# A change to a kernel

A Trainium2 kernel in Tile. Each change is traced through the code before it is run; then its result is given, and at the end why.

## The inputs

From the reference program:

~~~python
D_MODEL = 1024
BATCH = 1
SEQ = 256
DEPTH = 2
CHUNK = 64
HEAD_DIM = 64
NORM_EPS = 1e-6
D_RWKV = D_MODEL // 2
N_RWKV_HEADS = D_RWKV // HEAD_DIM
D_CONV = D_MODEL // 2
CONV_WIDTH = 31
LORA_DECAY = 64
LORA_ICLR = 64
LORA_GATE = 128
GN_EPS = 1e-5 * HEAD_DIM
CONV_LN_EPS = 1e-5
COLS_RWKV = 3 * D_RWKV + LORA_DECAY + LORA_ICLR + LORA_GATE
COLS_A = COLS_RWKV + 2 * D_CONV
N_FOX_HEADS = D_MODEL // HEAD_DIM
D_FOX = N_FOX_HEADS * HEAD_DIM
COLS_C = 4 * D_FOX + N_FOX_HEADS
Q_BLOCK = 128
D_FF = 2816
N_A_LAYERS = (DEPTH + 1) // 2
N_C_LAYERS = DEPTH // 2
kernel_name = "hybrid_rwkv7_conformer_fox_macaron"
_drawn_inputs = setup_inputs
def setup_inputs(seed: int = 0) -> dict:
    key = jax.random.key(seed)
    ks = list(jax.random.split(key, 40))
    def nrm(i, shape, scale):
        return scale * jax.random.normal(ks[i], shape, jnp.float32)
    def uni(i, shape, lo, hi):
        return jax.random.uniform(ks[i], shape, jnp.float32, minval=lo, maxval=hi)
    na, nc = N_A_LAYERS, N_C_LAYERS
    return {
        "x": nrm(0, (BATCH, SEQ, D_MODEL), 1.0),
        "norm_gains": 1.0 + nrm(1, (DEPTH, 6, D_MODEL), 0.02),
        "ffn_w_gate": nrm(2, (DEPTH, 2, D_MODEL, D_FF), D_MODEL ** -0.5),
        "ffn_w_up": nrm(3, (DEPTH, 2, D_MODEL, D_FF), D_MODEL ** -0.5),
        "ffn_w_down": nrm(4, (DEPTH, 2, D_FF, D_MODEL), D_FF ** -0.5),
        "a_w_in": nrm(5, (na, D_MODEL, COLS_A), D_MODEL ** -0.5),
        "a_shift_mu": uni(6, (na, COLS_RWKV), 0.0, 1.0),
        "a_decay_up": nrm(7, (na, LORA_DECAY, D_RWKV), 0.1),
        "a_decay_base": uni(8, (na, D_RWKV), -6.0, 1.0),
        "a_iclr_up": nrm(9, (na, LORA_ICLR, D_RWKV), 0.5 * LORA_ICLR ** -0.5),
        "a_iclr_base": nrm(10, (na, D_RWKV), 0.5),
        "a_gate_up": nrm(11, (na, LORA_GATE, D_RWKV), LORA_GATE ** -0.5),
        "a_k_k": 0.85 + nrm(12, (na, D_RWKV), 0.05),
        "a_k_a": 1.0 + nrm(13, (na, D_RWKV), 0.05),
        "a_r_k": nrm(14, (na, N_RWKV_HEADS, HEAD_DIM), 0.1),
        "a_lnx_g": 1.0 + nrm(15, (na, D_RWKV), 0.02),
        "a_lnx_b": nrm(16, (na, D_RWKV), 0.02),
        "b_conv_w": nrm(17, (na, CONV_WIDTH, D_CONV), CONV_WIDTH ** -0.5),
        "b_conv_b": nrm(18, (na, D_CONV), 0.02),
        "b_ln_g": 1.0 + nrm(19, (na, D_CONV), 0.02),
        "b_ln_b": nrm(20, (na, D_CONV), 0.02),
        "ab_w_out": nrm(21, (na, D_RWKV + D_CONV, D_MODEL), (D_RWKV + D_CONV) ** -0.5),
        "c_w_in": nrm(22, (nc, D_MODEL, COLS_C), D_MODEL ** -0.5),
        "c_forget_bias": 2.0 + nrm(23, (nc, N_FOX_HEADS), 0.5),
        "c_q_norm_g": 1.0 + nrm(24, (nc, HEAD_DIM), 0.02),
        "c_k_norm_g": 1.0 + nrm(25, (nc, HEAD_DIM), 0.02),
        "c_w_out": nrm(26, (nc, D_FOX, D_MODEL), D_FOX ** -0.5),
    }
def setup_inputs(seed=0):
    import zlib
    import numpy as np
    out = dict(_drawn_inputs(seed))
    spreads = {}
    factors = {'a_lnx_g': 5.08,
     'a_lnx_b': 4.491,
     'b_ln_g': 3.653,
     'b_ln_b': 3.789,
     'c_q_norm_g': 7.135,
     'c_k_norm_g': 7.916}
    for name, (base, spread) in spreads.items():
        noise = np.random.default_rng([zlib.crc32(name.encode()), seed]).standard_normal(out[name].shape)
        drawn = base * np.exp(spread * noise) if base else spread * noise
        out[name] = __import__('jax').numpy.asarray(drawn.astype(out[name].dtype))
    for name, factor in factors.items():
        out[name] = (out[name] * factor).astype(out[name].dtype)
    return out
~~~

## The kernel

This version passes the check below. Parts that the changes do not touch are left out, as marked.

~~~python
import numpy as np
import concourse.bass as bass
import concourse.tile as tile
from concourse import mybir
F32 = mybir.dt.float32
F32R = mybir.dt.float32r
BF16 = mybir.dt.bfloat16
AF = mybir.ActivationFunctionType
ALU = mybir.AluOpType
PSUM = bass.MemoryType.PSUM
P = 128
D = 1024
NB = 11
NPAGE = 28
NSMALL = 8
AX = mybir.AxisListType
NORM_EPS = 1e-6
class Stream:
    def __init__(self, kr, raws, ahead):
        self.kr, self.raws, self.ahead = kr, raws, ahead
        self.plan, self.tiles = [], []
        self.where, self.pages = {}, []
        self.first = {}
    def add(self, key, ap, cols):
        i = len(self.plan)
        n = ap.shape[1] // 1024
        self.plan.append(ap)
        self.where.setdefault(key, [])
        for g in range(n):
            self.where[key].append(len(self.pages))
            self.pages.append([i, g, cols, None])
    def load(self, n):
        kr = self.kr
        while len(self.tiles) < min(n, len(self.plan)):
            ap = self.plan[len(self.tiles)]
            raw = self.raws.tile([P, 2048], F32, name="raw")
            kr.nc.sync.dma_start(out=raw[:, 0:ap.shape[1]], in_=ap)
            self.tiles.append(raw)
    def page(self, n):
        pg = self.pages[n]
        if pg[3] is None:
            kr = self.kr
            i, g, cols, _ = pg
            self.load(i + 1 + self.ahead)
            raw = self.tiles[i][:, g * 1024:(g + 1) * 1024]
            hi, lo = kr.page(F32R, "whi"), kr.page(F32R, "wlo")
            kr.split(hi, lo, raw)
            pg[3] = tuple(z.rearrange("p (k f) -> p k f", f=cols) for z in (hi, lo))
        return pg[3]
    def upto(self, key):
        for n in range(max(self.where[key]) + 1):
            self.page(n)
    def get(self, key):
        return [self.page(n) for n in self.where[key]]
class Kernel:
    def __init__(self, tc, a, stages):
        self.tc, self.nc, self.a, self.stages = tc, tc.nc, a, stages
    def split(self, hi, lo, raw):
        self.nc.scalar.copy(out=hi, in_=raw)
        self.nc.vector.tensor_tensor(out=lo, in0=raw, in1=hi.bitcast(F32), op=ALU.subtract)
    def page(self, dtype=F32, name="pg"):
        return self.pg.tile([P, 1024], dtype, name=name, tag="pg")
    def bank(self, tag, bufs=1):
        return self.ps.tile([P, 512], F32, name=tag, bufs=bufs)
    def pow_half(self, out, v, n):
        self.nc.gpsimd.tensor_tensor(out=out, in0=v, in1=self.mhalf[:, :n], op=ALU.pow)
    def rstd_row(self, ss, name):
        v = self.s.tile([P, 1], F32, name=name + "v")
        self.nc.vector.tensor_scalar(out=v, in0=ss, scalar1=1.0 / D, scalar2=NORM_EPS, op0=ALU.mult, op1=ALU.add)
        r = self.s.tile([P, 1], F32, name=name + "r")
        self.pow_half(r, v, 1)
        return r
    def post(self, t, acc, gpost, half):
        nc = self.nc
        f = self.s.tile([P, D], F32, name="f", bufs=1)
        junk = self.s.tile([P, D], BF16, name="junk", tag="junk", bufs=1)[:, 0:512]
        ss = self.s.tile([P, 2], F32, name="ss")
# ... lines 78 to 81 left out
        s1 = self.s.tile([P, 1], F32, name="s1")
        nc.vector.tensor_tensor(out=s1, in0=ss[:, 0:1], in1=ss[:, 1:2], op=ALU.add)
        r = self.rstd_row(s1, "post")
        if half != 1.0:
            r2 = self.s.tile([P, 1], F32, name="post2")
# ... lines 87 to 92 left out
    def pre(self, t, j):
        nc = self.nc
        x = self.x[t]
        ts = slice(t * P, (t + 1) * P)
# ... lines 97 to 106 left out
        junk = self.s.tile([P, D], BF16, name="junk2", tag="junk", bufs=1)
        ss = self.s.tile([P, 1], F32, name="ss2")
        nc.scalar.activation(junk, x, AF.Square, accum_out=ss)
        return self.rstd_row(ss, "pre")
    def gain(self, j, k):
        return self.sp[:, 8 * j + k:8 * j + k + 1]
    def gpost(self, j):
        j = "0A13C4".index(str(j))
        g = self.s.tile([P, D], F32, name="gp", bufs=1)
        self.nc.sync.dma_start(out=g, in_=self.a["gpost"][j:j + 1, :].broadcast_to([P, D]))
        return g
    def passes(self, hi, lo, whi, wlo):
        return ((hi, whi), (hi, wlo), (lo, whi))
    def ffn(self, j, rstd, nxt, then):
        nc, a, W = self.nc, self.a, self.w
        units = [(0, 0), (1, 0), (0, 1), (1, 1)]
        units += [(b, t) for b in range(2, NB - 2) for t in range(2)]
        units += [(NB - 2, 0), (NB - 1, 0), (NB - 2, 1), (NB - 1, 1)]
        out = {}
        H, HT = {}, {}
        accs = [[self.bank(f"acc{t}{c}") for c in range(2)] for t in range(2)]
        gp = self.gpost(j)
        def gu(b, t):
            W.upto(("g", j, b))
            ps = self.bank("gu", 2)
            G = W.get(("g", j, b))
# ... lines 133 to 144 left out
        def tr(b, t):
            ps = self.bank("tr", 2)
            h = H.pop((b, t))
            for k in range(2):
                nc.tensor.transpose(out=ps[:, k * P:(k + 1) * P], in_=h[:, k * P:(k + 1) * P], identity=self.ident)
            ht = self.temp([2, 256], F32R)
            hh, hl = ht[:, 0, :], ht[:, 1, :]
            self.split(hh, hl, ps[:, 0:256])
            HT[b, t] = hh, hl
        def down(b, t):
            hh, hl = HT.pop((b, t))
# ... lines 156 to 170 left out
        for i in range(n + 2):
# ... lines 172 to 177 left out
            if i + 3 < n:
                W.upto(("g", j, units[i + 3][0]))
            elif then:
                W.upto(then.pop(0))
        return out
    def temp(self, shape, dtype=F32, name="sm"):
        n = int(np.prod(shape))
        t = self.hp.tile([P, 512], dtype, name=name, tag="sm", bufs=NSMALL)
        v = t[:, 0:n]
        if len(shape) > 1:
            v = v.rearrange("p (a b) -> p a b", b=shape[-1])
        return v
    def abank(self):
        self.turn = (self.turn + 1) % 4
        return self.bank(("acc00", "acc01", "acc10", "acc11")[self.turn])
    def xunit(self, key, t):
        ps = self.bank("gu", 2)
        G = self.w.get(key)
        n = 0
        for k in range(8):
            hi, lo = G[k // 2]
            xh, xl = (z[:, k, t * P:(t + 1) * P] for z in (self.xth, self.xtl))
            for l, r in self.passes(xh, xl, hi, lo):
                self.nc.tensor.matmul(ps, lhsT=l, rhs=r[:, k % 2], start=n == 0, stop=n == 23)
                n += 1
        return ps
    def wunit(self, key, groups):
        ps = self.bank("gu", 2)
        G = self.w.get(key)
        for j, g in enumerate(groups):
            n = 0
            for k in range(8):
                kp = 8 // len(G)
                hi, lo = (z[:, k % kp, g * P:(g + 1) * P] for z in G[k // kp])
                xh, xl = self.xth[:, k, :], self.xtl[:, k, :]
                for l, r in ((hi, xh), (lo, xh), (hi, xl)):
                    self.nc.tensor.matmul(ps[:, j * 256:(j + 1) * 256], lhsT=l, rhs=r, start=n == 0, stop=n == 23)
                    n += 1
        return ps[:, 0:256 * len(groups)].rearrange("p (g t) -> p g t", t=256)
    def outproj(self, j, key, y, gp, nxt):
        out = {}
        accs = [[self.bank(f"acc{t}{c}") for c in range(2)] for t in range(2)]
        ks = (4, 5, 6, 7, 0, 1, 2, 3) if key == "ao" else range(8)
        G = [self.w.get((key, k // 4))[k % 4] for k in range(8)]
        for t in range(2):
            for k in ks:
                hi, lo = G[k]
                yh, yl = y(k, t)
                for n, (l, r) in enumerate(self.passes(yh, yl, hi, lo)):
                    for c in range(2):
                        self.nc.tensor.matmul(accs[t][c], lhsT=l, rhs=r[:, 0, c * 512:(c + 1) * 512],
                                              start=k == ks[0] and n == 0, stop=k == ks[7] and n == 2)
            self.post(t, accs[t], gp, 1.0)
            if nxt is not None:
                out[t] = self.pre(t, nxt)
        return out
    def across(self, rstd):
        nc = self.nc
        rb = self.hp.tile([P, 256], F32, name="rb", bufs=1)
        for t in range(2):
            dg = self.temp([P])
            nc.vector.tensor_scalar(out=dg, in0=self.ident, scalar1=rstd[t], scalar2=None, op0=ALU.mult)
            ps = self.bank("tr", 2)
            nc.tensor.matmul(ps[:, 0:P], lhsT=self.ones, rhs=dg, start=True, stop=True)
            nc.scalar.copy(out=rb[:, t * P:(t + 1) * P], in_=ps[:, 0:P])
        return rb
    def mixer_c(self, j, rstd, nxt, then):
        nc, W, a = self.nc, self.w, self.a
        gp = self.gpost(j)
        qt, kt, gt, yh, yl = {}, {}, {}, {}, {}
        rho2 = {}
        for t in range(2):
            rho2[t] = self.s.tile([P, 1], F32, name=f"rho{t}")
            nc.vector.scalar_tensor_tensor(out=rho2[t], in0=rstd[t], scalar=1.0 / 64, in1=rstd[t], op0=ALU.mult, op1=ALU.mult)
        def norm_unit(name, c, t):
            dst = qt if name == "q" else kt
            if c not in dst:
                dst[c] = self.page().rearrange("p (g t) -> p g t", t=256)
            ps = self.xunit((name, c), t)
            sq = self.temp([8, 64])
            nc.scalar.activation(sq, ps.rearrange("p (h d) -> p h d", d=64), AF.Square)
            ss = self.s.tile([P, 8], F32, name="ss8")
            nc.vector.tensor_reduce(out=ss, in_=sq, axis=AX.X, op=ALU.add)
            v8 = self.s.tile([P, 8], F32, name="v8")
            nc.vector.tensor_scalar(out=v8, in0=ss, scalar1=rho2[t], scalar2=NORM_EPS, op0=ALU.mult, op1=ALU.add)
            r8 = self.s.tile([P, 8], F32, name="r8")
            self.pow_half(r8, v8, 8)
            f8 = self.s.tile([P, 8], F32, name="f8")
            nc.vector.tensor_scalar(out=f8, in0=r8, scalar1=rstd[t], scalar2=0.125 if name == "q" else 1.0, op0=ALU.mult, op1=ALU.mult)
            qn = self.temp([8, 64])
            nc.vector.tensor_tensor(out=qn, in0=ps.rearrange("p (h d) -> p h d", d=64), in1=f8.unsqueeze(2).broadcast_to([P, 8, 64]), op=ALU.mult)
            qn = qn.rearrange("p h d -> p (h d)")
            tp = self.bank("tr", 2)
            for g in range(4):
                nc.tensor.transpose(out=tp[:, g * P:(g + 1) * P], in_=qn[:, g * P:(g + 1) * P], identity=self.ident)
            gain = self.par("qg" if name == "q" else "kg")
            nc.scalar.activation(dst[c][:, :, t * P:(t + 1) * P], tp.rearrange("p (g t) -> p g t", t=P), AF.Copy, scale=gain)
        def v_unit(c, t):
            ps = self.xunit(("v", c), t)
            nc.scalar.activation(v[t][:, c * 512:(c + 1) * 512], ps, AF.Copy, scale=rstd[t])
        def gate_unit(c, h):
            if c not in gt:
                gt[c] = self.page().rearrange("p (g t) -> p g t", t=256)
            ps = self.wunit(("gate", c), (2 * h, 2 * h + 1))
            z = self.temp([2, 256])
            nc.vector.tensor_tensor(out=z, in0=ps, in1=rb.unsqueeze(1).broadcast_to([P, 2, 256]), op=ALU.mult)
            nc.scalar.activation(gt[c][:, 2 * h:2 * h + 2, :], z, AF.Sigmoid)
        def forget():
            ps = self.bank("tr", 2)[0:16, 0:256]
            n = 0
            for k in range(8):
                for l, r in ((fhi, self.xth), (flo, self.xth), (fhi, self.xtl)):
                    nc.tensor.matmul(ps, lhsT=l[:, k, :], rhs=r[:, k, :], start=n == 0, stop=n == 23)
                    n += 1
            z, e, l = (self.temp([256])[0:16] for _ in range(3))
            nc.vector.tensor_tensor(out=z, in0=ps, in1=rb[0:16, :], op=ALU.mult)
            nc.vector.tensor_scalar(out=z, in0=z, scalar1=self.par("fb")[0:16], scalar2=None, op0=ALU.add)
            nc.scalar.activation(e, z, AF.Abs)
            nc.scalar.activation(e, e, AF.Exp, scale=-1.0)
            nc.scalar.activation(l, e, AF.Ln, bias=1.0)
            nc.vector.scalar_tensor_tensor(out=z, in0=z, scalar=0.0, in1=l, op0=ALU.min, op1=ALU.subtract)
            cum = self.temp([256])[0:16]
            nc.vector.tensor_tensor_scan(out=cum, data0=z, data1=self.zeros[0:16, :], initial=0.0, op0=ALU.add, op1=ALU.add)
            nc.vector.tensor_scalar(out=cum, in0=cum, scalar1=-1.0, scalar2=None, op0=ALU.mult)
            flat = self.tc.dram_tile([4, 1024], F32, name="cumd")
            nc.sync.dma_start(out=flat.rearrange("a (h t) -> (a h) t", t=256), in_=cum)
            cb = []
            for q in range(4):
                pg = self.page()
                nc.sync.dma_start(out=pg, in_=flat[q:q + 1, :].broadcast_to([P, 1024]))
                cb.append(pg.rearrange("p (h t) -> p h t", t=256))
            for q in range(4):
                if q % 2 == 0:
                    cbm.append(self.page().rearrange("p (h t) -> p h t", t=P))
                m4 = self.causal.unsqueeze(1).broadcast_to([P, 4, P])
                nc.gpsimd.tensor_tensor(out=cbm[-1][:, 4 * (q % 2):4 * (q % 2) + 4, :], in0=cb[q][:, :, 0:P], in1=m4, op=ALU.add)
                nc.gpsimd.tensor_tensor(out=cb[q][:, :, P:256], in0=cb[q][:, :, P:256], in1=m4, op=ALU.add)
            return cb
        def pair(c, g):
            pts = []
            for hh in range(2):
                h, b = 8 * c + 2 * g + hh, 64 * hh
                q, k = qt[c][b:b + 64, g, :], kt[c][b:b + 64, g, :]
                ps = self.abank()
                nc.tensor.matmul(ps[:, 0:P], lhsT=q[:, 0:P], rhs=k[:, 0:P], start=True, stop=True)
                nc.tensor.matmul(ps[:, P:384], lhsT=q[:, P:256], rhs=k, start=True, stop=True)
                s = self.temp([384])
                m = self.s.tile([P, 2], F32, name="m", bufs=4)
                for t, sl, bias in ((0, slice(0, P), cbm[h // 8][:, h % 8, :]), (1, slice(P, 384), cb[h // 4][:, h % 4, :])):
                    nc.vector.tensor_tensor_reduce(out=s[:, sl], in0=ps[:, sl], in1=bias, op0=ALU.add, op1=ALU.max, scale=1.0, scalar=-3e38,
                                                   accum_out=m[:, t:t + 1])
                nm = self.s.tile([P, 2], F32, name="nm", bufs=4)
                nc.vector.tensor_scalar(out=nm, in0=m, scalar1=-1.0, scalar2=None, op0=ALU.mult)
                den = self.s.tile([P, 2], F32, name="den", bufs=4)
                for t, sl in ((0, slice(0, P)), (1, slice(P, 384))):
                    nc.scalar.activation(s[:, sl], s[:, sl], AF.Exp, bias=nm[:, t:t + 1], accum_out=den[:, t:t + 1])
                rd = self.s.tile([P, 2], F32, name="rd", bufs=4)
                nc.vector.reciprocal(out=rd, in_=den)
                for t, sl in ((0, slice(0, P)), (1, slice(P, 384))):
                    nc.gpsimd.tensor_scalar(out=s[:, sl], in0=s[:, sl], scalar1=rd[:, t:t + 1], scalar2=None, op0=ALU.mult)
                tp = self.bank("tr", 2)
                for i in range(3):
                    nc.tensor.transpose(out=tp[:, i * P:(i + 1) * P], in_=s[:, i * P:(i + 1) * P], identity=self.ident)
                pt = self.temp([384])
                if hh:
                    nc.scalar.copy(out=pt, in_=tp[:, 0:384])
                else:
                    nc.vector.tensor_copy(out=pt, in_=tp[:, 0:384])
                pts.append((h, b, pt))
            po = self.abank()
            for h, b, pt in pts:
                nc.tensor.matmul(po[b:b + 64, 0:256], lhsT=v[0][:, h * 64:h * 64 + 64], rhs=pt[:, 0:256], start=True, stop=False, skip_group_check=True)
                nc.tensor.matmul(po[b:b + 64, P:256], lhsT=v[1][:, h * 64:h * 64 + 64], rhs=pt[:, 256:384], start=False, stop=True, skip_group_check=True)
            y = self.temp([256])
            nc.vector.tensor_tensor(out=y, in0=po[:, 0:256], in1=gt[c][:, g, :], op=ALU.mult)
            if c not in yh:
                yh[c], yl[c] = (self.page(F32R).rearrange("p (g t) -> p g t", t=256) for _ in range(2))
            self.split(yh[c][:, g, :], yl[c][:, g, :], y)
        cbm = []
        W.upto(("k", 0))
        norm_unit("q", 0, 0)
        norm_unit("k", 0, 0)
        fraw = self.temp([8, 16])
        nc.sync.dma_start(out=fraw, in_=a["cf"])
        fhi, flo = self.temp([8, 16], F32R), self.temp([8, 16], F32R)
        self.split(fhi, flo, fraw)
        rb = self.across(rstd)
        cb = forget()
        norm_unit("q", 0, 1)
        norm_unit("k", 0, 1)
        v = [self.page(), self.page()]
        W.upto(("v", 0))
        v_unit(0, 0)
        v_unit(0, 1)
        W.upto(("gate", 0))
        gate_unit(0, 0)
        gate_unit(0, 1)
        W.upto(("q", 1))
        for i, (name, t) in enumerate((("q", 0), ("q", 1), ("k", 0), ("k", 1))):
            if t == 0:
                W.upto((name, 1))
            norm_unit(name, 1, t)
            pair(0, i)
        W.upto(("v", 1))
        for t in range(2):
            v_unit(1, t)
        W.upto(("gate", 1))
        gate_unit(1, 0)
        gate_unit(1, 1)
        W.upto(("co", 1))
        for g in range(4):
            pair(1, g)
        for key in then:
            W.upto(key)
        return self.outproj(j, "co", lambda k, t: tuple(z[k // 4][:, k % 4, t * P:(t + 1) * P] for z in (yh, yl)), gp, nxt)
    def mixer_a(self, j, rstd, nxt, then):
        nc, W, a, s = self.nc, self.w, self.a, self.s
        V = nc.vector
        gp = self.gpost(j)
        half = lambda pg: pg.rearrange("p (t f) -> p t f", t=2)
        grp = lambda pg: pg.rearrange("p (g t) -> p g t", t=256)
        par = self.par
        DEC = float(np.exp(-0.5))
        def mm(out, lhsT, rhs, start=True, stop=True):
            nc.tensor.matmul(out, lhsT=lhsT, rhs=rhs, start=start, stop=stop, skip_group_check=True)
        rows = half(self.page())
        nc.sync.dma_start(out=rows[:, 0, :], in_=a["arow"][0:1, :].broadcast_to([P, 512]))
        nc.sync.dma_start(out=rows[:, 1, :], in_=a["arow"][1:2, :].broadcast_to([P, 512]))
        lnb = self.temp([512])
        nc.sync.dma_start(out=lnb, in_=a["arow"][2:3, :].broadcast_to([P, 512]))
        lups = half(self.page())
        nc.sync.dma_start(out=lups, in_=a["alup"])
        selr = s.tile([P, 4, 2], F32, name="selr", bufs=1)
        for g in range(4):
            V.tensor_scalar(out=selr[:, g, :], in0=self.sel, scalar1=par("rk", g), scalar2=None, op0=ALU.mult)
        oka = s.tile([P, 4], F32, name="oka", bufs=1)
# ... lines 414 to 432 left out
        def shifted(dst, ps, mu):
            n, d = self.temp([2, 256]), self.temp([2, 256])
            V.tensor_tensor(out=n, in0=ps, in1=rb.unsqueeze(1).broadcast_to([P, 2, 256]), op=ALU.mult)
            nc.gpsimd.tensor_tensor(out=d[:, :, 1:256], in0=n[:, :, 0:255], in1=n[:, :, 1:256], op=ALU.subtract)
            nc.gpsimd.tensor_scalar(out=d[:, :, 0:1], in0=n[:, :, 0:1], scalar1=-1.0, scalar2=None, op0=ALU.mult)
            for i in range(2):
                V.scalar_tensor_tensor(out=dst[:, i, :], in0=d[:, i, :], scalar=mu(i), in1=n[:, i, :], op0=ALU.mult, op1=ALU.add)
        W.upto(("alora",))
        lora = self.temp([2, 256])
        shifted(lora, self.wunit(("alora",), (0, 1)), lambda i: par("mul", i))
        W.upto(("ak",))
        nc.scalar.activation(lora[0:64, 0, :], lora[0:64, 0, :], AF.Tanh)
        nc.scalar.activation(lora[:, 1, :], lora[:, 1, :], AF.Sigmoid)
        sg, ic = grp(self.page()), grp(self.page())
        for dst, b, bias in ((sg, 0, "db"), (ic, 64, "ib")):
# ... lines 448 to 453 left out
        gg = half(self.page())
# ... lines 455 to 467 left out
        nc.scalar.activation(epx, epx, AF.Exp, scale=-DEC)
        ep = self.page()
        nc.scalar.activation(ep, dc, AF.Exp, scale=-DEC)
        en = dc
        nc.scalar.activation(en, dc, AF.Exp, scale=DEC)
# ... lines 473 to 485 left out
        nn = s.tile([P, 4, 8], F32, name="nn", bufs=1)
# ... lines 487 to 512 left out
        bo = s.tile([P, 16], F32, name="bo", bufs=1)
# ... lines 514 to 556 left out
        G, T, WT = blk(self.page()), blk(self.page()), blk(self.page())
        b8 = lambda v: v.unsqueeze(1).broadcast_to([P, 8, 64])
        def each(t, lhsT, rhs):
            ps = self.abank().rearrange("p (h x) -> p h x", x=64)
            for h in range(8):
                for c in range(2):
                    cs = slice(64 * c, 64 * c + 64)
                    mm(ps[cs, h, :], lhsT(cs, h), rhs(cs, h))
            return ps
        for lv in range(6):
            for t in range(2):
# ... lines 568 to 578 left out
                if lv < 5:
                    pt = each(t, lambda cs, h: G[cs, t, h, :], lambda cs, h: WT[cs, t, h, :])
                V.tensor_tensor(out=G[:, t], in0=pg, in1=G[:, t], op=ALU.add)
                if lv < 5:
                    V.tensor_tensor(out=T[:, t], in0=pt, in1=T[:, t], op=ALU.add)
        Gg, Wg = half(self.page()), half(self.page())
        for t in range(2):
            b = bo[:, t * 8:t * 8 + 8].unsqueeze(2).broadcast_to([P, 8, 64])
            h8 = lambda v: v.rearrange("p (h d) -> p h d", d=64)
            nc.gpsimd.tensor_tensor(out=Gg[:, t, :], in0=rows[:, 1, :], in1=gg[:, t, :], op=ALU.mult)
            for c in range(2):
                cs = slice(64 * c, 64 * c + 64)
                nc.gpsimd.tensor_tensor(out=h8(Wg[cs, t, :]), in0=h8(vz[t][cs, c, :]), in1=b[cs], op=ALU.mult)
            nc.gpsimd.tensor_tensor(out=Wg[:, t, :], in0=Wg[:, t, :], in1=lnb, op=ALU.add)
            nc.gpsimd.tensor_tensor(out=Wg[:, t, :], in0=Wg[:, t, :], in1=gg[:, t, :], op=ALU.mult)
        yh, yl = ([grp(self.page(F32R)) for _ in range(2)] for _ in range(2))
        conv = cv
        for d in range(31):
            sh = d
# ... lines 598 to 600 left out
                    V.tensor_scalar(out=conv[:, g, :], in0=glu[:, g, :], scalar1=w, scalar2=par("cb", g), op0=ALU.mult, op1=ALU.add)
                else:
                    V.scalar_tensor_tensor(out=conv[:, g, sh:256], in0=glu[:, g, 0:256 - sh], scalar=w, in1=conv[:, g, sh:256], op0=ALU.mult, op1=ALU.add)
        def conv_norm(t):
            tp = self.bank("tr", 2)
            for g in range(4):
                nc.tensor.transpose(out=tp[:, g * P:(g + 1) * P], in_=conv[:, g, t * P:(t + 1) * P], identity=self.ident)
            st = s.tile([P, 6], F32, name="st")
            V.bn_stats(out=st, in_=tp)
            mv = s.tile([P, 2], F32, name="mv")
            V.bn_aggr(out=mv, in_=st)
            v1 = s.tile([P, 1], F32, name="v1")
            V.tensor_scalar(out=v1, in0=mv[:, 1:2], scalar1=1e-5, scalar2=None, op0=ALU.add)
            r1 = s.tile([P, 1], F32, name="r1")
            self.pow_half(r1, v1, 1)
            xc = self.temp([512])
            V.tensor_scalar(out=xc, in0=tp, scalar1=mv[:, 0:1], scalar2=r1, op0=ALU.subtract, op1=ALU.mult)
            tq = self.bank("tr", 2)
            for g in range(4):
                nc.tensor.transpose(out=tq[:, g * P:(g + 1) * P], in_=xc[:, g * P:(g + 1) * P], identity=self.ident)
            yb = self.temp([4, P])
            for g in range(4):
                nc.scalar.activation(yb[:, g, :], tq[:, g * P:(g + 1) * P], AF.Silu, scale=par("cg", g), bias=par("cn", g))
            ts = slice(t * P, (t + 1) * P)
            self.split(yh[1][:, :, ts], yl[1][:, :, ts], yb)
        for t in range(2):
            conv_norm(t)
        W.upto(("ao", 1))
        R = half(self.page())
        S = s.tile([P, 4, 64], F32, name="S", bufs=1)
        SB = self.temp([4, P])
        nc.gpsimd.memset(SB, 0.0)
        h8 = lambda v: v.rearrange("p (h d) -> p h d", d=64)
        epg = ep.rearrange("p g (c t) -> p g c t", t=64)
        for ch in range(4):
# ... lines 636 to 641 left out
        for ch in range(4):
# ... lines 643 to 676 left out
            if c == 1:
                s8 = s.tile([P, 8], F32, name="s8")
                V.tensor_reduce(out=s8, in_=py, axis=AX.X, op=ALU.add)
                V.tensor_scalar(out=s8, in0=s8, scalar1=1.0 / 64, scalar2=None, op0=ALU.mult)
                b8h = lambda v: v.unsqueeze(2).broadcast_to([P, 8, 64])
                yc = self.temp([8, 64])
                V.tensor_tensor(out=yc, in0=py, in1=b8h(s8), op=ALU.subtract)
                y2 = self.temp([8, 64])
                nc.scalar.activation(y2, yc, AF.Square)
                q8 = s.tile([P, 8], F32, name="q8")
                V.tensor_reduce(out=q8, in_=y2, axis=AX.X, op=ALU.add)
                V.tensor_scalar(out=q8, in0=q8, scalar1=1.0 / 64, scalar2=64e-5, op0=ALU.mult, op1=ALU.add)
                g8 = s.tile([P, 8], F32, name="g8")
# ... lines 690 to 695 left out
                for g in range(4):
                    nc.tensor.transpose(out=tp[:, g * P:(g + 1) * P], in_=yc[:, g * P:(g + 1) * P], identity=self.ident)
                ts = slice(t * P, (t + 1) * P)
                self.split(yh[0][:, :, ts], yl[0][:, :, ts], tp.rearrange("p (g t) -> p g t", t=P))
        W.upto(("ao", 0))
        for key in then:
            W.upto(key)
        return self.outproj(j, "ao", lambda k, t: tuple(z[k // 4][:, k % 4, t * P:(t + 1) * P] for z in (yh, yl)), gp, nxt)
    def par(self, name, i=0):
        o = PAR[name] + i
        return self.sp[:, o:o + 1]
    def plan(self, stages):
        W, a = self.w, self.a
        flat = lambda ap: ap.rearrange("p k f -> p (k f)")
        for st in stages:
            if st in "0134":
                j = int(st)
                l, f = j // 3, j % 3
                for n in range(NB + 1):
                    if n < NB:
                        for h in range(2):
                            W.add(("g", j, n), flat(a["wgu"][l, f, n, h]), 512)
                    if n >= 1:
                        W.add(("d", j, n - 1), flat(a["wd"][l, f, n - 1]), 1024)
            if st == "A":
                for i, name in enumerate(("av", "alora", "ak", "ar", "acv", "acg")):
                    if name == "alora":
                        W.add((name,), flat(a["alora"]), 256)
                        continue
                    for h in range(2):
                        W.add((name,), flat(a["ain"][i - (i > 1), h]), 512)
                for h in (2, 3, 0, 1):
                    W.add(("ao", h // 2), flat(a["aout"][h]), 1024)
            if st == "C":
                for c in range(2):
                    for i, name in enumerate(("q", "k", "v", "gate") if c == 0 else ("q", "k", "v", "gate")):
                        for h in range(2):
                            W.add((name, c), flat(a["cin"][2 * i + c, h]), 512)
                for h in range(4):
                    W.add(("co", h // 2), flat(a["cout"][h]), 1024)
    def run(self, out):
        tc, nc, a = self.tc, self.nc, self.a
        self.turn = 0
        with tc.tile_pool(name="c", bufs=1) as c, tc.tile_pool(name="raw", bufs=4) as raw, tc.tile_pool(name="pg", bufs=NPAGE) as pg, \
                tc.tile_pool(name="h", bufs=2) as hp, tc.tile_pool(name="s", bufs=2) as s, tc.tile_pool(name="ps", bufs=1, space=PSUM) as ps:
            self.s, self.ps, self.pg, self.hp = s, ps, pg, hp
            cst = c.tile([P, a["cst"].shape[1]], F32, name="cst")
# ... lines 743 to 746 left out
            self.zb = c.tile([P, 512], BF16, name="zb")
            nc.gpsimd.memset(self.zb, 0.0)
            self.restart = c.tile([P, 1024], BF16, name="restart")
            nc.gpsimd.memset(self.restart, 1.0)
            nc.gpsimd.memset(self.restart.rearrange("p (n t) -> p n t", t=64)[:, :, 0:1], 0.0)
            self.x = [c.tile([P, D], F32, name=f"x{t}") for t in range(2)]
            W = self.w = Stream(self, raw, 3)
            self.plan(self.stages)
            nc.sync.dma_start(out=self.x[0], in_=a["x"][0:P, :])
            nc.sync.dma_start(out=cst, in_=a["cst"])
            self.sp = c.tile([P, a["sp"].shape[1]], F32, name="sp")
            nc.sync.dma_start(out=self.sp, in_=a["sp"])
            W.load(2)
            self.mhalf = c.tile([P, 16], F32, name="mhalf")
            nc.gpsimd.memset(self.mhalf, -0.5)
            self.zeros = c.tile([P, 256], F32, name="zeros")
            nc.gpsimd.memset(self.zeros, 0.0)
            self.xth = c.tile([P, 8, 256], F32R, name="xth")
            self.xtl = c.tile([P, 8, 256], F32R, name="xtl")
            nc.sync.dma_start(out=self.x[1], in_=a["x"][P:2 * P, :])
            order = "0A13C4"
            rstd = {t: self.pre(t, order.index(self.stages[0])) for t in range(2)}
            first = lambda st: {"A": [("av",), ("alora",)], "C": [("q", 0), ("k", 0)]}.get(st) or [("g", int(st), 0), ("g", int(st), 0), ("g", int(st), 0), ("g", int(st), 1)]
            for n, st in enumerate(self.stages):
                nx = self.stages[n + 1] if n + 1 < len(self.stages) else None
                f = getattr(self, {"A": "mixer_a", "C": "mixer_c"}.get(st, "ffn"))
                rstd = f(st if st in "AC" else int(st), rstd, None if nx is None else order.index(nx), [] if nx is None else first(nx))
            for t in range(2):
                nc.sync.dma_start(out=out[t * P:(t + 1) * P, :], in_=self.x[t])
PAR = {}
def layout(i):
    i = {k: np.asarray(v) for k, v in i.items()}
    L = {}
    L["x"] = i["x"].reshape(256, D)
    gu = np.stack([i["ffn_w_gate"], i["ffn_w_up"]], axis=3)
    gu = gu.reshape(2, 2, 2, 4, P, 2, NB, 256)
    L["wgu"] = gu.transpose(0, 1, 6, 2, 4, 3, 5, 7).reshape(2, 2, NB, 2, P, 4, 512)
    rows = lambda w, *lead: w.reshape(*lead, -1, 2, P, D).swapaxes(-3, -2)
# ... lines 785 to 791 left out
    sp = []
    def put(name, v):
        PAR[name] = sum(z.shape[1] for z in sp)
        sp.append(v)
    put("gains", np.concatenate([col(g[l, j]) for l in range(2) for j in (0, 2, 4)], axis=1))
    put("qg", np.tile(i["c_q_norm_g"][0], 2)[:, None])
    put("kg", np.tile(i["c_k_norm_g"][0], 2)[:, None])
    put("fb", np.tile(i["c_forget_bias"][0], 8)[:, None])
# ... lines 800 to 821 left out
def body(tc, out, stages="0A13C4", **a):
    Kernel(tc, a, stages).run(out)
def kernel(**inputs):
# ... lines 825 to 828 left out
    for name, v in layout(inputs).items():
        arrays[f"in_{name}_dram"] = v
        args[name] = nc.dram_tensor(f"in_{name}_dram", v.shape, mybir.dt.from_np(v.dtype), kind="ExternalInput").ap()
    out = nc.dram_tensor("out_0_dram", (256, D), F32, kind="ExternalOutput").ap()
# ... lines 833 to 837 left out
~~~

## The check

Each version is built for the chip and then run in the instruction-level simulator with its race detector on. The run must end, and the outputs must be finite and agree with the reference within bounds. A version can fail by a data race, a semaphore race, a deadlock, NaN or inf, wrong values, a read of memory that it has not written, or a refusal by the build. The simulator fills memory that was never written with NaN and refuses most reads of bytes that still belong to an earlier tile. Tile gives a tile its slot at its first write; tiles of one tag take their slots in the order in which the code first writes them, while other ready work may be reordered; a deadlock over slots is found when the kernel is built.

## Change 1, to the kernel above

~~~diff
--- before.py
+++ after.py
@@ -11,8 +11,9 @@
 P = 128
 D = 1024
 NB = 11
-NPAGE = 28
-NSMALL = 8
+NPAGE = 18
+NWEIGHT = 10
+NSMALL = {"sm": 3, "sa": 5}
 AX = mybir.AxisListType
 NORM_EPS = 1e-6
 class Stream:
@@ -20,7 +21,7 @@
         self.kr, self.raws, self.ahead = kr, raws, ahead
         self.plan, self.tiles = [], []
         self.where, self.pages = {}, []
-        self.first = {}
+        self.turn, self.mode = 0, "mix"
     def add(self, key, ap, cols):
         i = len(self.plan)
         n = ap.shape[1] // 1024
@@ -43,7 +44,11 @@
             i, g, cols, _ = pg
             self.load(i + 1 + self.ahead)
             raw = self.tiles[i][:, g * 1024:(g + 1) * 1024]
-            hi, lo = kr.page(F32R, "whi"), kr.page(F32R, "wlo")
+            tag = self.mode
+            if tag == "mix":
+                self.turn = (self.turn + 1) % (NPAGE + NWEIGHT)
+                tag = "w" if self.turn * NWEIGHT % (NPAGE + NWEIGHT) < NWEIGHT else "pg"
+            hi, lo = kr.page(F32R, "whi", tag), kr.page(F32R, "wlo", tag)
             kr.split(hi, lo, raw)
             pg[3] = tuple(z.rearrange("p (k f) -> p k f", f=cols) for z in (hi, lo))
         return pg[3]
@@ -58,8 +63,8 @@
     def split(self, hi, lo, raw):
         self.nc.scalar.copy(out=hi, in_=raw)
         self.nc.vector.tensor_tensor(out=lo, in0=raw, in1=hi.bitcast(F32), op=ALU.subtract)
-    def page(self, dtype=F32, name="pg"):
-        return self.pg.tile([P, 1024], dtype, name=name, tag="pg")
+    def page(self, dtype=F32, name="pg", tag="pg"):
+        return self.pg.tile([P, 1024], dtype, name=name, tag=tag, bufs={"pg": NPAGE, "w": NWEIGHT}[tag])
     def bank(self, tag, bufs=1):
         return self.ps.tile([P, 512], F32, name=tag, bufs=bufs)
     def pow_half(self, out, v, n):
@@ -118,6 +123,7 @@
     def passes(self, hi, lo, whi, wlo):
         return ((hi, whi), (hi, wlo), (lo, whi))
     def ffn(self, j, rstd, nxt, then):
+        self.w.mode = "mix"
         nc, a, W = self.nc, self.a, self.w
         units = [(0, 0), (1, 0), (0, 1), (1, 1)]
         units += [(b, t) for b in range(2, NB - 2) for t in range(2)]
@@ -147,7 +153,7 @@
             h = H.pop((b, t))
             for k in range(2):
                 nc.tensor.transpose(out=ps[:, k * P:(k + 1) * P], in_=h[:, k * P:(k + 1) * P], identity=self.ident)
-            ht = self.temp([2, 256], F32R)
+            ht = self.temp([2, 256], F32R, "sa")
             hh, hl = ht[:, 0, :], ht[:, 1, :]
             self.split(hh, hl, ps[:, 0:256])
             HT[b, t] = hh, hl
@@ -180,9 +186,9 @@
             elif then:
                 W.upto(then.pop(0))
         return out
-    def temp(self, shape, dtype=F32, name="sm"):
+    def temp(self, shape, dtype=F32, tag="sm"):
         n = int(np.prod(shape))
-        t = self.hp.tile([P, 512], dtype, name=name, tag="sm", bufs=NSMALL)
+        t = self.hp.tile([P, 512], dtype, name=tag, tag=tag, bufs=NSMALL[tag])
         v = t[:, 0:n]
         if len(shape) > 1:
             v = v.rearrange("p (a b) -> p a b", b=shape[-1])
@@ -313,53 +319,63 @@
                 nc.gpsimd.tensor_tensor(out=cbm[-1][:, 4 * (q % 2):4 * (q % 2) + 4, :], in0=cb[q][:, :, 0:P], in1=m4, op=ALU.add)
                 nc.gpsimd.tensor_tensor(out=cb[q][:, :, P:256], in0=cb[q][:, :, P:256], in1=m4, op=ALU.add)
             return cb
-        def pair(c, g):
-            pts = []
+        SL = ((0, slice(0, P)), (1, slice(P, 384)))
+        prob, pts = {}, {}
+        def scores(c, g):
             for hh in range(2):
                 h, b = 8 * c + 2 * g + hh, 64 * hh
                 q, k = qt[c][b:b + 64, g, :], kt[c][b:b + 64, g, :]
                 ps = self.abank()
                 nc.tensor.matmul(ps[:, 0:P], lhsT=q[:, 0:P], rhs=k[:, 0:P], start=True, stop=True)
                 nc.tensor.matmul(ps[:, P:384], lhsT=q[:, P:256], rhs=k, start=True, stop=True)
-                s = self.temp([384])
-                m = self.s.tile([P, 2], F32, name="m", bufs=4)
-                for t, sl, bias in ((0, slice(0, P), cbm[h // 8][:, h % 8, :]), (1, slice(P, 384), cb[h // 4][:, h % 4, :])):
-                    nc.vector.tensor_tensor_reduce(out=s[:, sl], in0=ps[:, sl], in1=bias, op0=ALU.add, op1=ALU.max, scale=1.0, scalar=-3e38,
-                                                   accum_out=m[:, t:t + 1])
-                nm = self.s.tile([P, 2], F32, name="nm", bufs=4)
-                nc.vector.tensor_scalar(out=nm, in0=m, scalar1=-1.0, scalar2=None, op0=ALU.mult)
-                den = self.s.tile([P, 2], F32, name="den", bufs=4)
-                for t, sl in ((0, slice(0, P)), (1, slice(P, 384))):
-                    nc.scalar.activation(s[:, sl], s[:, sl], AF.Exp, bias=nm[:, t:t + 1], accum_out=den[:, t:t + 1])
-                rd = self.s.tile([P, 2], F32, name="rd", bufs=4)
+                p = self.temp([384], tag="sa")
+                nm, den, rd = (self.s.tile([P, 2], F32, name=z, bufs=4) for z in ("nm", "den", "rd"))
+                bias = cbm[h // 8][:, h % 8, :], cb[h // 4][:, h % 4, :]
+                for t, sl in SL:
+                    nc.vector.tensor_tensor_reduce(out=p[:, sl], in0=ps[:, sl], in1=bias[t], op0=ALU.add, op1=ALU.min, scale=-1.0, scalar=3e38,
+                                                   accum_out=nm[:, t:t + 1])
+                for t, sl in SL:
+                    nc.scalar.activation(p[:, sl], p[:, sl], AF.Exp, scale=-1.0, bias=nm[:, t:t + 1], accum_out=den[:, t:t + 1])
                 nc.vector.reciprocal(out=rd, in_=den)
-                for t, sl in ((0, slice(0, P)), (1, slice(P, 384))):
-                    nc.gpsimd.tensor_scalar(out=s[:, sl], in0=s[:, sl], scalar1=rd[:, t:t + 1], scalar2=None, op0=ALU.mult)
+                for t, sl in SL:
+                    nc.gpsimd.tensor_tensor(out=p[:, sl], in0=p[:, sl], in1=rd[:, t:t + 1].broadcast_to([P, sl.stop - sl.start]), op=ALU.mult)
+                prob[h] = p
+        def turn(c, g):
+            for hh in range(2):
+                h = 8 * c + 2 * g + hh
+                p = prob.pop(h)
                 tp = self.bank("tr", 2)
                 for i in range(3):
-                    nc.tensor.transpose(out=tp[:, i * P:(i + 1) * P], in_=s[:, i * P:(i + 1) * P], identity=self.ident)
-                pt = self.temp([384])
+                    nc.tensor.transpose(out=tp[:, i * P:(i + 1) * P], in_=p[:, i * P:(i + 1) * P], identity=self.ident)
+                pt = self.temp([384], tag="sa")
                 if hh:
                     nc.scalar.copy(out=pt, in_=tp[:, 0:384])
                 else:
                     nc.vector.tensor_copy(out=pt, in_=tp[:, 0:384])
-                pts.append((h, b, pt))
+                pts[h] = pt
+        def values(c, g):
             po = self.abank()
-            for h, b, pt in pts:
+            for hh in range(2):
+                h, b = 8 * c + 2 * g + hh, 64 * hh
+                pt = pts.pop(h)
                 nc.tensor.matmul(po[b:b + 64, 0:256], lhsT=v[0][:, h * 64:h * 64 + 64], rhs=pt[:, 0:256], start=True, stop=False, skip_group_check=True)
                 nc.tensor.matmul(po[b:b + 64, P:256], lhsT=v[1][:, h * 64:h * 64 + 64], rhs=pt[:, 256:384], start=False, stop=True, skip_group_check=True)
             y = self.temp([256])
             nc.vector.tensor_tensor(out=y, in0=po[:, 0:256], in1=gt[c][:, g, :], op=ALU.mult)
-            if c not in yh:
-                yh[c], yl[c] = (self.page(F32R).rearrange("p (g t) -> p g t", t=256) for _ in range(2))
-            self.split(yh[c][:, g, :], yl[c][:, g, :], y)
+            if c == 0 and g == 0:
+                y0.extend(self.page(F32R).rearrange("p (g t) -> p g t", t=256) for _ in range(2))
+            hi, lo = (z[:, g, :] for z in y0) if c == 0 else (z[:, 4 + g, :] for z in (self.xth, self.xtl))
+            self.split(hi, lo, y)
+        y0 = []
         cbm = []
         W.upto(("k", 0))
+        W.mode = "w"
         norm_unit("q", 0, 0)
         norm_unit("k", 0, 0)
         fraw = self.temp([8, 16])
         nc.sync.dma_start(out=fraw, in_=a["cf"])
-        fhi, flo = self.temp([8, 16], F32R), self.temp([8, 16], F32R)
+        ff = self.temp([2, 128], F32R, "sa")
+        fhi, flo = (ff[:, i, :].rearrange("p (k f) -> p k f", f=16) for i in range(2))
         self.split(fhi, flo, fraw)
         rb = self.across(rstd)
         cb = forget()
@@ -372,24 +388,33 @@
         W.upto(("gate", 0))
         gate_unit(0, 0)
         gate_unit(0, 1)
-        W.upto(("q", 1))
-        for i, (name, t) in enumerate((("q", 0), ("q", 1), ("k", 0), ("k", 1))):
-            if t == 0:
-                W.upto((name, 1))
-            norm_unit(name, 1, t)
-            pair(0, i)
-        W.upto(("v", 1))
-        for t in range(2):
-            v_unit(1, t)
-        W.upto(("gate", 1))
-        gate_unit(1, 0)
-        gate_unit(1, 1)
+        units = [lambda n=n, t=t: norm_unit(n, 1, t) for n in ("q", "k") for t in range(2)]
+        units += [lambda t=t: v_unit(1, t) for t in range(2)] + [lambda h=h: gate_unit(1, h) for h in range(2)]
+        keys = ("q", "k", "v", "gate")
+        pairs = [(c, g) for c in range(2) for g in range(4)]
+        for i in range(len(units)):
+            if i % 2 == 0:
+                W.upto((keys[i // 2], 1))
+            units[i]()
+            for n, f in ((i, scores), (i - 1, turn), (i - 2, values)):
+                if 0 <= n < 8 and not (n >= 4 and f is values):
+                    f(*pairs[n])
+        W.upto(("co", 0))
+        W.mode = "pg"
         W.upto(("co", 1))
-        for g in range(4):
-            pair(1, g)
+        values(*pairs[4])
+        values(*pairs[5])
+        for n in (8, 9):
+            for m, f in ((n - 1, turn), (n - 2, values)):
+                if 6 <= m < 8:
+                    f(*pairs[m])
+        W.mode = "mix"
         for key in then:
             W.upto(key)
-        return self.outproj(j, "co", lambda k, t: tuple(z[k // 4][:, k % 4, t * P:(t + 1) * P] for z in (yh, yl)), gp, nxt)
+        def y(k, t):
+            ts = slice(t * P, (t + 1) * P)
+            return tuple(z[:, k, ts] for z in (y0 if k < 4 else (self.xth, self.xtl)))
+        return self.outproj(j, "co", y, gp, nxt)
     def mixer_a(self, j, rstd, nxt, then):
         nc, W, a, s = self.nc, self.w, self.a, self.s
         V = nc.vector
@@ -403,8 +428,6 @@
         rows = half(self.page())
         nc.sync.dma_start(out=rows[:, 0, :], in_=a["arow"][0:1, :].broadcast_to([P, 512]))
         nc.sync.dma_start(out=rows[:, 1, :], in_=a["arow"][1:2, :].broadcast_to([P, 512]))
-        lnb = self.temp([512])
-        nc.sync.dma_start(out=lnb, in_=a["arow"][2:3, :].broadcast_to([P, 512]))
         lups = half(self.page())
         nc.sync.dma_start(out=lups, in_=a["alup"])
         selr = s.tile([P, 4, 2], F32, name="selr", bufs=1)
@@ -438,7 +461,8 @@
             for i in range(2):
                 V.scalar_tensor_tensor(out=dst[:, i, :], in0=d[:, i, :], scalar=mu(i), in1=n[:, i, :], op0=ALU.mult, op1=ALU.add)
         W.upto(("alora",))
-        lora = self.temp([2, 256])
+        W.mode = "w"
+        lora = self.temp([2, 256], tag="sa")
         shifted(lora, self.wunit(("alora",), (0, 1)), lambda i: par("mul", i))
         W.upto(("ak",))
         nc.scalar.activation(lora[0:64, 0, :], lora[0:64, 0, :], AF.Tanh)
@@ -581,17 +605,18 @@
                 V.tensor_tensor(out=G[:, t], in0=pg, in1=G[:, t], op=ALU.add)
                 if lv < 5:
                     V.tensor_tensor(out=T[:, t], in0=pt, in1=T[:, t], op=ALU.add)
-        Gg, Wg = half(self.page()), half(self.page())
+        lnb = self.temp([512], tag="sa")
+        nc.sync.dma_start(out=lnb, in_=a["arow"][2:3, :].broadcast_to([P, 512]))
+        Gg, Wg = gg, half(self.page())
         for t in range(2):
             b = bo[:, t * 8:t * 8 + 8].unsqueeze(2).broadcast_to([P, 8, 64])
             h8 = lambda v: v.rearrange("p (h d) -> p h d", d=64)
-            nc.gpsimd.tensor_tensor(out=Gg[:, t, :], in0=rows[:, 1, :], in1=gg[:, t, :], op=ALU.mult)
             for c in range(2):
                 cs = slice(64 * c, 64 * c + 64)
                 nc.gpsimd.tensor_tensor(out=h8(Wg[cs, t, :]), in0=h8(vz[t][cs, c, :]), in1=b[cs], op=ALU.mult)
             nc.gpsimd.tensor_tensor(out=Wg[:, t, :], in0=Wg[:, t, :], in1=lnb, op=ALU.add)
             nc.gpsimd.tensor_tensor(out=Wg[:, t, :], in0=Wg[:, t, :], in1=gg[:, t, :], op=ALU.mult)
-        yh, yl = ([grp(self.page(F32R)) for _ in range(2)] for _ in range(2))
+            nc.gpsimd.tensor_tensor(out=gg[:, t, :], in0=rows[:, 1, :], in1=gg[:, t, :], op=ALU.mult)
         conv = cv
         for d in range(31):
             sh = d
@@ -622,13 +647,13 @@
             for g in range(4):
                 nc.scalar.activation(yb[:, g, :], tq[:, g * P:(g + 1) * P], AF.Silu, scale=par("cg", g), bias=par("cn", g))
             ts = slice(t * P, (t + 1) * P)
-            self.split(yh[1][:, :, ts], yl[1][:, :, ts], yb)
+            self.split(self.xth[:, 4:8, ts], self.xtl[:, 4:8, ts], yb)
         for t in range(2):
             conv_norm(t)
         W.upto(("ao", 1))
         R = half(self.page())
         S = s.tile([P, 4, 64], F32, name="S", bufs=1)
-        SB = self.temp([4, P])
+        SB = self.temp([4, P], tag="sa")
         nc.gpsimd.memset(SB, 0.0)
         h8 = lambda v: v.rearrange("p (h d) -> p h d", d=64)
         epg = ep.rearrange("p g (c t) -> p g c t", t=64)
@@ -679,9 +704,9 @@
                 V.tensor_reduce(out=s8, in_=py, axis=AX.X, op=ALU.add)
                 V.tensor_scalar(out=s8, in0=s8, scalar1=1.0 / 64, scalar2=None, op0=ALU.mult)
                 b8h = lambda v: v.unsqueeze(2).broadcast_to([P, 8, 64])
-                yc = self.temp([8, 64])
+                yc = self.temp([8, 64], tag="sa")
                 V.tensor_tensor(out=yc, in0=py, in1=b8h(s8), op=ALU.subtract)
-                y2 = self.temp([8, 64])
+                y2 = self.temp([8, 64], tag="sa")
                 nc.scalar.activation(y2, yc, AF.Square)
                 q8 = s.tile([P, 8], F32, name="q8")
                 V.tensor_reduce(out=q8, in_=y2, axis=AX.X, op=ALU.add)
@@ -696,11 +721,13 @@
                 for g in range(4):
                     nc.tensor.transpose(out=tp[:, g * P:(g + 1) * P], in_=yc[:, g * P:(g + 1) * P], identity=self.ident)
                 ts = slice(t * P, (t + 1) * P)
-                self.split(yh[0][:, :, ts], yl[0][:, :, ts], tp.rearrange("p (g t) -> p g t", t=P))
+                self.split(self.xth[:, 0:4, ts], self.xtl[:, 0:4, ts], tp.rearrange("p (g t) -> p g t", t=P))
+        W.mode = "pg"
         W.upto(("ao", 0))
+        W.mode = "mix"
         for key in then:
             W.upto(key)
-        return self.outproj(j, "ao", lambda k, t: tuple(z[k // 4][:, k % 4, t * P:(t + 1) * P] for z in (yh, yl)), gp, nxt)
+        return self.outproj(j, "ao", lambda k, t: tuple(z[:, k, t * P:(t + 1) * P] for z in (self.xth, self.xtl)), gp, nxt)
     def par(self, name, i=0):
         o = PAR[name] + i
         return self.sp[:, o:o + 1]
@@ -759,8 +786,7 @@
             W.load(2)
             self.mhalf = c.tile([P, 16], F32, name="mhalf")
             nc.gpsimd.memset(self.mhalf, -0.5)
-            self.zeros = c.tile([P, 256], F32, name="zeros")
-            nc.gpsimd.memset(self.zeros, 0.0)
+            self.zeros = self.zb.bitcast(F32)
             self.xth = c.tile([P, 8, 256], F32R, name="xth")
             self.xtl = c.tile([P, 8, 256], F32R, name="xtl")
             nc.sync.dma_start(out=self.x[1], in_=a["x"][P:2 * P, :])
~~~

### Trace

1. Hunks in order.
- Constants: `NPAGE` 28 becomes 18 "pg" plus `NWEIGHT` 10 "w"; `NSMALL` 8 becomes 3 "sm" plus 5 "sa".
- `Stream`: `turn`, `mode`; weight pages choose a tag. `page` takes a tag.
- `ffn`: sets `mode = "mix"`; `ht` moves to "sa". `temp`: `name` becomes `tag`.
- `mixer_c`: `pair` becomes `scores`, `turn`, `values`; negated softmax; the second half's y goes to `xth`/`xtl`; `fhi`/`flo` share one tile; co pages choose modes.
- `mixer_a`: `lnb` loaded late; `Gg` aliases `gg`; both y halves live in `xth`/`xtl`; `lora`, `SB`, `yc`, `y2`, `lnb` go to "sa".
- `zeros` becomes a view of `zb`.

2. Space. Pages stay 18 + 10 = 28 of 4096 bytes; small tiles stay 3 + 5 = 8 of 2048 bytes. `m` and `zeros` go. There is no growth.

3. Mix rule. `self.turn * 10 % 28 < 10` repeats every 14 turns. In turns 1..14 the residues are 10, 20, 2, 12, 22, 4, 14, 24, 6, 16, 26, 8, 18, 0: five "w" and nine "pg". Every window of 14 pages, at hi and lo each, takes 10 "w" and 18 "pg" slots. A g key is four pages (8 slots) and a d key two pages (4 slots). g0, g1, d0, g2 are 14 pages, filling both tags exactly as the old 28 did. A starved tag inside ffn's steady window is not seen.

4. Softmax. Does the sign hold? The reduce now forms `-(ps + bias)` with `scale=-1.0` and accumulates `ALU.min` from 3e38, so `nm` is minus the row maximum. This takes scale as multiplying the op0 result, and the Trainium skill does not say so. The exponent is `-1 * p + nm`, the score minus its maximum, by the skill page on ScalarE's `func(scale * in + bias)`. A masked score becomes a large positive p and exponentiates to 0. Each accumulator column is written before use: `nm` by two reduces, `den` by two Exp calls. The reduce has one PSUM input. The gpsimd multiply has p and the broadcast `rd`, both in SBUF, so it is legal.

5. Pipeline indices. The pairs are (0,0)..(0,3), (1,0)..(1,3). Trip i=0 runs scores 0. Trip 2 runs scores 2, turn 1, values 0. Trip 4 runs scores 4 after units 0..3 have made `qt[1]` and `kt[1]`. Trip 7 runs scores 7, turn 6, and skips values 5. After the loop come values 4, values 5, then turn 7, values 6, values 7. Every pair gets each stage once, and `gt[1]` and the second columns of `v` precede values 4. The entries of `prob` and `pts` use distinct h keys.

6. "sa" slots, five. Can the order lock? On trip 2, p1 (2) and pt0 (2) are live, and p2's first head takes the fifth. p2's second head needs a release. values(0)'s matmuls only need pt0, `v` and a free acc bank, and its y is an "sm" tile; they are ready and may be moved ahead. They free both pt0 slots, so p2's second head and pt1's first head go. The p1 tiles are freed by the transposes in turn(1), which write "tr", not "sa". Trip 2 closes.

7. Trips 6 and 7, with values 4 and 5 deferred. Live are p5 (2), pt4 (2), p6 first. p6 second takes a p5 slot after turn(5)'s transposes; pt5 first takes the other. pt5 second needs pt4 released by values(4). Its bank: abank gives scores 6 two banks, scores 7 two banks, then values 4 the bank of scores 6's first head, whose reader already has its p slot. So values(4)'s matmuls can run and free two slots: pt5 second and p7 first. p7 second then takes a p6 slot after turn(6)'s first transposes. Their "tr" banks are freed by the pt5 copies, which have slots. The chain ends without a cycle.

8. "w" in mixer_c. v0, gate0, q1, k1, v1, gate1 each need 8 of 10; each upto precedes that key's own two units, and the previous key's reads do not wait on it. ("co",0) takes 8 of "w" after gate1's units. ("co",1) takes 8 of "pg" beside at most `v` 2, `gt[1]`, `y0` 2, `qt[1]`, `kt[1]`, two cb and one cbm: 10 + 8 = 18. It fits, and five of the ten are freed by scores already in code.

9. "pg" at the start. q0 and k0 are 8 pages; a window of 8 gives two or three "w", so up to 12 "pg" slots. With `qt`, `kt` and four cb that is 18; cbm waits. Its release is norm_unit("q", 0, 1), whose "sm" and "tr" tiles follow `z`, `e`, `l`, `cum` and forget's bank, none of which needs cbm. `cum` is the fourth "sm" tile: `e` and `l` are dead by then. It closes.

10. `xth` reuse. Values of c=1 write `xth[:, 4 + g, :]`, all after the last gate unit in code, so the tracked write-after-read holds. `y(k, t)` reads `y0` for k<4 and `xth[:, k]` from 4. In `outproj`, `pre` runs for t=0 before t=1 reads; part of `pre` is left out, but it defines `ts` for its own t, and the y read for t=1 is columns 128..255. In mixer_a conv goes to 4:8 and rwkv to 0:4, matching the old `z[k // 4]`.

11. mixer_a order. `Wg` now reads `gg` before `gg` is multiplied by `rows[:, 1, :]` in place, per t, so values match the old `Gg`. `lnb` is loaded before its first add. "sa" holds `lnb`, `SB`, `yc`, `y2`: four. Whether three "sm" and 18 "pg" suffice across 414-432, 448-485 and 643-676 is left out; ffn's left-out `gu` temporaries likewise.

12. `zeros`. `zb` is 512 bf16, memset to 0 before use, so its view is 256 fp32 zeros, which the scan reads as `[0:16, :]`. `ff` of [2, 128] gives two [8, 16] views, both written by split before forget.

13. Weighing. No printed line yields a certain fault. The riskiest new access is the "sa" ring on trips 6 and 7, closed by values(4), whose bank and inputs are free. The remaining doubt is a slot cycle in left-out parts of mixer_a or ffn. The forecast is that the version passes, with deadlock as the chief alternative.

Verdict before the run: it passes the check (chance of passing: 70 in 100).

### Result

The version passed the check.

## Why change 1 passed

A near version deadlocked:

~~~text
DeadlockException: Deadlock detected!
Tile gp_3802 (needed by I-3803, InstDMACopy from kernel.py::121) is waiting for a slot of tag 'gp' (without tag= or offset=, a tile's tag is its name) of pool 's' (bufs=1); all of that tag's slots are held by gp_1642.
Tile sm_1737 (needed by I-1792, InstTensorScalarPtr from kernel.py::460) is waiting for a slot of tag 'sm' (without tag= or offset=, a tile's tag is its name) of pool 'h' (bufs=3); all of that tag's slots are held by sm_1647, sm_1787, sm_1788.
[cut]
~~~

From that version to this one (the hunks that bear on the fault; 12 others are left out):

~~~diff
--- before.py
+++ after.py
@@ -396,11 +398,16 @@
             units[i]()
             for n, f in ((i, scores), (i - 1, turn), (i - 2, values)):
-                if 0 <= n < 8 and not (n >= 4 and i < 4):
+                if 0 <= n < 8 and not (n >= 4 and f is values):
                     f(*pairs[n])
+        W.upto(("co", 0))
+        W.mode = "pg"
         W.upto(("co", 1))
+        values(*pairs[4])
+        values(*pairs[5])
         for n in (8, 9):
             for m, f in ((n - 1, turn), (n - 2, values)):
-                if m < 8:
+                if 6 <= m < 8:
                     f(*pairs[m])
+        W.mode = "mix"
         for key in then:
             W.upto(key)
@@ -425,6 +429,4 @@
         nc.sync.dma_start(out=rows[:, 0, :], in_=a["arow"][0:1, :].broadcast_to([P, 512]))
         nc.sync.dma_start(out=rows[:, 1, :], in_=a["arow"][1:2, :].broadcast_to([P, 512]))
-        lnb = self.temp([512])
-        nc.sync.dma_start(out=lnb, in_=a["arow"][2:3, :].broadcast_to([P, 512]))
         lups = half(self.page())
         nc.sync.dma_start(out=lups, in_=a["alup"])
@@ -460,5 +462,6 @@
                 V.scalar_tensor_tensor(out=dst[:, i, :], in0=d[:, i, :], scalar=mu(i), in1=n[:, i, :], op0=ALU.mult, op1=ALU.add)
         W.upto(("alora",))
-        lora = self.temp([2, 256])
+        W.mode = "w"
+        lora = self.temp([2, 256], tag="sa")
         shifted(lora, self.wunit(("alora",), (0, 1)), lambda i: par("mul", i))
         W.upto(("ak",))
@@ -603,9 +606,10 @@
                 if lv < 5:
                     V.tensor_tensor(out=T[:, t], in0=pt, in1=T[:, t], op=ALU.add)
-        Gg, Wg = half(self.page()), half(self.page())
+        lnb = self.temp([512], tag="sa")
+        nc.sync.dma_start(out=lnb, in_=a["arow"][2:3, :].broadcast_to([P, 512]))
+        Gg, Wg = gg, half(self.page())
         for t in range(2):
             b = bo[:, t * 8:t * 8 + 8].unsqueeze(2).broadcast_to([P, 8, 64])
             h8 = lambda v: v.rearrange("p (h d) -> p h d", d=64)
-            nc.gpsimd.tensor_tensor(out=Gg[:, t, :], in0=rows[:, 1, :], in1=gg[:, t, :], op=ALU.mult)
             for c in range(2):
                 cs = slice(64 * c, 64 * c + 64)
~~~

The tightest place the near run exposes is the "sm" ring of three in `shifted`. It takes `n` and `d`, both needed until `V.scalar_tensor_tensor(out=dst[:, i, :]` writes the result. When that result is `lora`, it takes its slot only at this write.

In the near version `lnb = self.temp([512])` was loaded at the start of `mixer_a` and read only by the later `Wg` addition. `lora = self.temp([2, 256])` was also "sm". Four tiles were therefore needed at once in three slots. The message fits: line 460 of the near version is the printed `V.scalar_tensor_tensor(out=dst[:, i, :]`, and I-1792 at that line needs sm_1737 while sm_1647, sm_1787 and sm_1788 hold every slot. The numbers name the tiles. After gp_1642 come its load, `rows` and two loads, and then `lnb` as 1647. After `lora` as 1737 come the bank and the 48 matmuls of `wunit`, then `n` as 1787 and `d` as 1788; the three instructions after them lead to I-1792. The `gp` wait is likely a consequence, because gp_1642 belongs to a mixer that cannot finish. The deciding rule, that a tile gets its slot at first write, comes from the check's description.

Now `lora = self.temp([2, 256], tag="sa")` takes `lora` out of the ring, and `lnb` is an "sa" tile loaded just before its readers. `n` and `d` fit in three.

A second fault may have stood there, not run: `not (n >= 4 and i < 4)` allowed values(4) at i=6, before gate_unit(1, 1) read `self.xth`. It was a fault if the near version's `values` already wrote `self.xth` for c=1, a line that the hunks shown do not print. `f is values` with the deferred calls prevents that. No run shows the chip.

The trace in hindsight. Steps 6, 7 and 10 closed `mixer_c`'s slot ring and the reuse of `xth`; their counts hold, including values(4) getting the bank of scores 6's first head.

Step 11 is false in "`lnb`, `SB`, `yc`, `y2`: four": the "sa" tiles named in `mixer_a` are five, `lora` included. The same step left "sm" to left-out lines, though `shifted` is printed and its count of `n`, `d` and the moved `lora` could have been closed. That was the near version's fault, so the pass was reached without closing the main risk.

The pass settles step 4's doubt on `scale=-1.0` in the simulator, and the slot doubts of steps 3 and 11 at build.

To carry over. When a shared ring of temporaries is cut to a few slots, count at each first write the tiles still awaiting a reader, including a long-lived one loaded early and a destination that takes its slot only after its inputs.
